# A change to a kernel

A Trainium2 kernel in raw Bass. Each change is traced through the code before it is run; then its result is given, and at the end why.

## The inputs

From the reference program:

~~~python
D_MODEL = 1024
BATCH = 1
SEQ = 512
DEPTH = 2
DEC_BATCH = 8
DEC_SEQ = 8
PAST_LEN = 256
PAGE_SIZE = 128
EPS = 1e-6
DN_HEADS = 4
DN_HEAD_DIM = 128
DN_WIDTH = DN_HEADS * DN_HEAD_DIM
CONV_WIDTH = 4
DN_CHUNK = 64
SWA_GROUPS = ((128, 1), (512, 4), (2048, 16))
N_SWA_GROUPS = len(SWA_GROUPS)
SWA_HEADS = 4
SWA_HEAD_DIM = 64
SWA_WIDTH = N_SWA_GROUPS * SWA_HEADS * SWA_HEAD_DIM
SWA_OUT = SWA_HEADS * SWA_HEAD_DIM
SWA_BLOCK = 128
ROPE_THETA = 10000.0
POOL_WINDOWS = (2, 4, 8, 16)
N_POOL_GROUPS = len(POOL_WINDOWS)
POOL_GROUP = 384
POOL_WIDTH = N_POOL_GROUPS * POOL_GROUP
POOL_BUF = max(POOL_WINDOWS) - 1
N_BRANCH = 3
IN_SIZES = (3 * DN_WIDTH, DN_WIDTH, DN_HEADS, DN_HEADS, 3 * SWA_WIDTH, POOL_WIDTH, N_BRANCH * D_MODEL)
IN_COLS = sum(IN_SIZES)
PEER_KEYS = 128
PEER_EXPERTS = PEER_KEYS * PEER_KEYS
PEER_HEADS = 8
PEER_TOPK = 16
PEER_DKEY = 256
PEER_BLOCK = 128
kernel_name = "hybrid_deltanet_dilated_pool_peer_step"
~~~

The reference program's inputs, by name, type and shape:

~~~text
x_prompt: float32 [1, 512, 1024]
x_sample: float32 [8, 8, 1024]
state_delta: float32 [2, 8, 4, 128, 128]
state_conv: float32 [2, 8, 3, 1536]
cache_win0: float32 [2, 8, 128, 2, 4, 64]
cache_win1: float32 [2, 8, 256, 2, 4, 64]
cache_win2: float32 [2, 8, 256, 2, 4, 64]
state_pool: float32 [2, 8, 15, 1536]
norm_mix: float32 [2, 1024]
w_in: float32 [2, 1024, 8968]
conv_w: float32 [2, 4, 1536]
a_log: float32 [2, 4]
dt_bias: float32 [2, 4]
dn_norm: float32 [2, 128]
w_pool: float32 [2, 4, 384, 384]
pool_scale: float32 [2, 1536]
w_branch: float32 [2, 2304, 1024]
w_out: float32 [2, 1024, 1024]
norm_ffn: float32 [2, 1024]
peer_query: float32 [2, 1024, 2048]
peer_subkeys: float32 [2, 2, 128, 128]
peer_up: float32 [2, 16384, 1024]
peer_down: float32 [2, 16384, 1024]
norm_final: float32 [1024]
~~~

## The kernel

This version passes the check below. Parts that the changes do not touch are left out, as marked.

~~~python
import math
import numpy as np
from contextlib import ExitStack
import concourse.bass as bass
from concourse import mybir
F32 = mybir.dt.float32
U32 = mybir.dt.uint32
ALU = mybir.AluOpType
ACT = mybir.ActivationFunctionType
AX = mybir.AxisListType
D = 1024
DEPTH = 2
SEQ, NB, NT = 512, 8, 8
PAST = 256
EPS = 1e-6
H, HD = 4, 128
QKV = 3 * H * HD
CONV = 4
GROUPS = ((128, 1), (512, 4), (2048, 16))
SLOTS, SD = 4, 64
SW = len(GROUPS) * SLOTS * SD
POOLS = (2, 4, 8, 16)
PG = 384
PW = len(POOLS) * PG
PBUF = max(POOLS) - 1
C_Z, C_AB, C_B = QKV, QKV + 512, QKV + 512 + 2 * H
C_U = C_B + 3 * SW
C_G = C_U + PW
IN_COLS = C_G + 3 * D
KEYS, PH, TOPK = 128, 8, 16
EXPERTS = KEYS * KEYS
NQ = PH * 2
P = 128
TILES = 5
KT = D // P
NS = NB * NT
TOK = SEQ + NS
HALF = TOK // 2
ROWS = [P, P, P, P, NS]
LEVELS = 7
_names = {}
def fresh(name):
    _names[name] = _names.get(name, 0) + 1
    return f"{name}_{_names[name]}"
# ... lines 45 to 47 left out
CONST = {}
# ... lines 49 to 52 left out
    CONST[_name] = (_at, _n)
# ... lines 54 to 56 left out
def constants():
# ... lines 58 to 74 left out
    for _, dil in GROUPS[1:]:
# ... lines 76 to 81 left out
    for _, dil in GROUPS[1:]:
        seg.append((PAST + t - np.arange(PAST)[None]) % dil == 0)
    for _, dil in GROUPS:
# ... lines 85 to 91 left out
    cnt = [1.0 / np.minimum(float(w), np.arange(16) + 1.0) for w in POOLS]
    put("count", np.tile(np.stack(cnt)[None], (P, 1, 1)))
# ... lines 94 to 97 left out
class Semaphores:
    def __init__(self, make, keep):
        self.loaded = make("loaded")
        self.loaded2 = make("loaded2")
        self.loaded3 = make("loaded3")
        self.map0 = make("map0")
        self.map1 = make("map1")
# ... lines 105 to 113 stand in the diff
        self.link_pool = make("link_pool")
        self.pe_a = make("pe_a")
        self.pe_b = make("pe_b")
        self.pe_c = make("pe_c")
        self.pe_d = make("pe_d")
        self.pe_e = make("pe_e")
        self.act_a = make("act_a")
        self.act_b = make("act_b")
        self.act_c = make("act_c")
        self.act_d = make("act_d")
        self.act_e = make("act_e")
        self.dve_a = make("dve_a")
        self.dve_b = make("dve_b")
        self.dve_c = make("dve_c")
        self.dve_d = make("dve_d")
        self.dve_e = make("dve_e")
        self.pool_a = make("pool_a")
# ... lines 131 to 133 left out
        self.filled = make("filled")
# ... lines 135 to 144 left out
        self.gate_in = make("gate_in")
# ... lines 146 to 162 left out
        self.normed = make("normed")
        self.turned = make("turned")
        self.out_done = make("out_done")
        self.st_scaled = make("st_scaled")
# ... lines 167 to 172 stand in the diff
        self.gate_stored = [keep(f"gate_stored{i}") for i in range(GATE_OUT)]
# ... lines 174 to 179 stand in the diff
    def __call__(self, ins):
        ins.then_inc(self.sem, 1)
        self.n += 1
        self.eng.wait_ge(self.sem, self.base + self.n)
def bc(ap, dim, n):
    v = ap.unsqueeze(dim)
    shape = list(v.shape)
    shape[dim] = n
    return v.broadcast_to(shape)
def table(g, name, rows=P):
    o, n = CONST[name]
    return g.consts[0:rows, o:o + n]
def ident(g, rows=P):
    return table(g, "ident", rows)[:, 0:rows]
def layer(ap, l):
    names = " ".join(f"d{i}" for i in range(len(ap.shape) - 1))
    first = names.split(" ")[0]
    return ap[bass.ds(l, 1)].rearrange(f"a {names} -> (a {first}) {names[len(first) + 1:]}")
def clear_semaphores(nc, g):
    with nc.Block() as block:
        @block.gpsimd
# ... lines 201 to 211 stand in the diff
                sp.dma_start(gam[:], gamma.broadcast_to([P, D])).then_inc(s.loaded, 16)
                for to, src in sources:
                    sp.dma_start(to, src).then_inc(s.loaded3, 16)
                if sources:
                    sp.wait_ge(s.loaded3, 16 * len(sources))
# ... lines 217 to 271 left out
        last = nc.tensor.matmul(part_b(g, u), weights(k), rhs(k)[:, HALF:TOK], start=k == 0, stop=k == nk - 1)
    last.then_inc(done, 1)
def part_a(g, u):
    return g.ps[:, u % BANKS_A, 0:HALF]
def part_b(g, u):
    return g.ps[:, BANKS_A + u % BANKS_B, 0:HALF]
def part_b_prompt(g, u):
    return part_b(g, u)[:, 0:SEQ - HALF]
def part_b_samples(g, u):
    return part_b(g, u)[:, SEQ - HALF:HALF].rearrange("p (b j) -> p b j", b=NB)
def load_slabs(sp, g, ring, sources, ahead=0):
    slab = (g.s.slab0, g.s.slab1)
    for i, src in enumerate(sources):
# ... lines 285 to 290 left out
def slab_ready(eng, g, i, ahead=0):
    if i >= ahead:
        eng.wait_ge((g.s.slab0, g.s.slab1)[i % 2], 16 * ((i - ahead) // 2 + 1))
def slab_view(ring, i, nk, w):
    return ring[:, i % 2, 0:nk * w].rearrange("p (k c) -> p k c", k=nk)
def rows_of(w):
    return w.rearrange("(k p) c -> p k c", p=P)
# ... lines 298 to 320 stand in the diff
    wab = sb("wab", [P, KT, 8])
    ext, tail = sb("ext", [P, 12, EXT]), sb("tail", [P, 12, 27])
    vrows, old, new = sb("vrows", [61, P]), sb("old", [24, QKV]), sb("new", [27, QKV])
    sq, rn = sb("sq", [P, 4, TOK]), sb("rn", [P, NORMED, TOK])
    ones = g.ones
    samples = ext[:, :, EXT_S:EXT].rearrange("p c (b j) -> p c b j", b=NB)
# ... lines 327 to 376 left out
        def _(pool):
            nc.gpsimd.memset(ext[:, :, 0:CONV - 1], 0.0).then_inc(s.filled, 1)
            nc.gpsimd.memset(ab[:], 0.0).then_inc(s.filled, 1)
# ... lines 380 to 481 left out
    qT = lambda n, h: cc[:, h, cols(n)]
# ... lines 483 to 491 left out
    units = [unit for step in steps for unit in step]
# ... lines 493 to 716 left out
    sq, rn, junk = kbg[:, 2, 0:H * NS], kbg[:, 3, 0:H * NS], kbg[:, 3, H * NS:H * NS + HD]
# ... lines 718 to 925 left out
            def means(n):
                dve.wait_ge(s.squared, n + 1)
                link(nc.vector.tensor_scalar(mean[:, n], mean[:, n], 1.0 / HD, EPS, ALU.mult, ALU.add))
                nc.vector.reciprocal(mean[:, n], mean[:, n]).then_inc(s.mean_in, 1)
# ... lines 930 to 984 left out
GATE_UNITS = 3 * KT
GATE_RING = 3
GATE_OUT = 2
class Gates:
    def __init__(self, nc, g, t, l, sb):
        self.nc, self.g, self.l = nc, g, l
        self.w = rows_of(layer(t["w_in"], l))
        self.rows = layer(t["gate_rows"], l)
        self.ring, self.out = sb("gate_ring", [P, GATE_RING, KT, P]), sb("gate_out", [P, GATE_OUT, TOK])
    def load(self, eng, i):
        j, b = divmod(i, 3)
        c = C_G + b * D + j * P
        eng.dma_start(self.ring[:, i % GATE_RING], self.w[:, :, c:c + P]).then_inc(self.g.s.gate_weights[i % GATE_RING], 16)
# ... lines 998 to 1002 left out
    def project(self, pe, v):
        nc, g, s = self.nc, self.g, self.g.s
        i, at = v // 2, v % 2 * HALF
# ... lines 1006 to 1013 left out
    def copy(self, act, v):
        g, s = self.g, self.g.s
        i, at = v // 2, v % 2 * HALF
        if v % 2 == 0 and (self.l or i >= GATE_OUT):
            act.wait_ge(s.gate_stored[i % GATE_OUT], 16 * (self.l * (GATE_UNITS // GATE_OUT) + i // GATE_OUT))
# ... lines 1019 to 1042 stand in the diff
    s = g.s
    ring = sb("ring", [P, 2, KT * WB])
    qk = sb("qk", [P, TILES, 2 * SW])
    tmp = sb("tmp", [P, 2, 4 * 24 * 32])
# ... lines 1047 to 1052 left out
    def store_rows(eng, kv, done):
        count = 0
        for i in range(3):
            src = lambda n: (qk[0:ROWS[n], n, SW + i * 256:SW + (i + 1) * 256], value(n)[:, i * 256:(i + 1) * 256])[kv]
# ... lines 1057 to 1067 left out
        def _(sp):
            load_slabs(sp, g, ring, [rows_of(w_in)[:, :, C_B + i * WB:C_B + (i + 1) * WB] for i in range(6)])
            sp.wait_ge(s.dve_a, 2 * TILES)
            sp.wait_ge(s.stored, store_rows(sp, 0, s.stored))
# ... lines 1072 to 1147 left out
def window_prompt(nc, g, l, vals, qkT, gates, sb):
    s = g.s
    sc, pT = sb("sc", [P, 2, 1280]), sb("pT", [P, 2, 10, P])
    stat = sb("stat", [P, 2, 4])
    units = [(n, h) for n in range(4) for h in range(SLOTS)]
    qT = lambda n, i, h: qkT[(h % 2) * SD:(h % 2 + 1) * SD, 2 * i + h // 2, cols(n)]
    kTt = lambda m0, m1, i, h: qkT[(h % 2) * SD:(h % 2 + 1) * SD, 6 + 2 * i + h // 2, m0 * P:m1 * P]
    def segments(n):
        out, at = [], 0
# ... lines 1157 to 1163 left out
    with nc.Block() as block:
        @block.gpsimd
        def _(pool):
            for i in range(len(units)):
                gates.store(pool, i)
            pool.wait_ge(s.values_stored, (l + 1) * VALUE_STORES)
# ... lines 1170 to 1233 left out
        def _(dve):
# ... lines 1235 to 1255 left out
            for u in range(len(units)):
# ... lines 1257 to 1259 left out
                dve.wait_ge(s.act_a, u + 1)
                link(nc.vector.reciprocal(stat[:, u % 2, 3:4], stat[:, u % 2, 2:3]))
                nc.vector.tensor_scalar(sc[:, u % 2, 0:w], sc[:, u % 2, 0:w], stat[:, u % 2, 3:4], None, ALU.mult).then_inc(s.dve_b, 1)
                if u:
# ... lines 1264 to 1270 stand in the diff
    apart = sb("apart", [P, 6, NB, 2, NT])
    sT = sb("sT", [P, 20, NS])
    sc, pT, stat = sb("sc", [NS, 2, 832]), sb("pT", [P, 2, 8, NS]), sb("stat", [NS, 2, 4])
# ... lines 1274 to 1280 left out
    with nc.Block() as block:
        @block.gpsimd
        def _(pool):
            for i in range(done, GATE_UNITS):
                gates.store(pool, i)
            for i in range(GATE_OUT):
                pool.wait_ge(s.gate_stored[i], 16 * (l + 1) * (GATE_UNITS // GATE_OUT))
        @block.sync
        def _(sp):
            for b in range(NB):
                if b >= RING:
                    sp.wait_ge(s.act_a, 3 * (b - RING + 1))
                for i, (j0, j1) in enumerate(((0, 1), (1, 3), (3, 5))):
                    sp.dma_start(kc[:, b % RING, j0:j1], caches[i][b, 0:(j1 - j0) * P, 0].rearrange("(m p) c -> p m c", p=P)
# ... lines 1295 to 1300 stand in the diff
                pe.wait_ge(key_rows[b % RING], 48 * (b // RING + 1))
                for q in range(3):
                    if b:
                        pe.wait_ge(s.act_a, 3 * (b - 1) + q + 1)
# ... lines 1305 to 1396 left out
        def _(dve):
# ... lines 1398 to 1418 left out
            for h in range(SLOTS):
# ... lines 1420 to 1423 left out
                nc.vector.tensor_scalar(sc[:, h % 2], sc[:, h % 2], stat[:, h % 2, 3:4], None, ALU.mult).then_inc(s.dve_d, 1)
                dve.wait_ge(s.pe_e, h + 1)
                r = (h % 2) * SD
                nc.vector.tensor_copy(g.ob[r:r + SD, h // 2, SEQ:TOK], g.ps[r:r + SD, 1 + h % 2, 0:NS]).then_inc(s.dve_c, 1)
# ... lines 1428 to 1605 stand in the diff
                pe.wait_ge(s.loaded, 16)
                pe.wait_ge(s.dve_b, KT)
                for u in range(8):
# ... lines 1609 to 1616 left out
                for k in range(KT):
                    for i in range(2):
                        last = nc.tensor.matmul(g.ps[i * NS:(i + 1) * NS, 4, :], merged[:, k, cols(4)], w_out[:, k, i * 512:(i + 1) * 512],
                                                start=k == 0, stop=k == KT - 1)
                last.then_inc(s.pe_b, 1)
# ... lines 1622 to 1636 stand in the diff
                    dve.wait_ge(s.dve_a, u + 1)
                    if b:
                        link(nc.vector.tensor_tensor(merged[:, j, :], merged[:, j, :], term[:], ALU.add))
# ... lines 1640 to 1654 left out
        parts, at = [], 0
        for shape in ((KT, TOK), (3, KT, P), (2, P), (2, P)):
# ... lines 1657 to 1661 left out
        self.hT, self.ring, self.keys, self.keysT = parts
class Router:
    def __init__(self, nc, g, sb, sc, sc0, ids, gates):
        self.nc, self.g, self.sc, self.sc0, self.ids, self.gates = nc, g, sc, sc0, ids, gates
        self.top, self.at = sb("top", [P, 2, TOPK]), sb("at", [P, 2, TOPK], U32)
# ... lines 1667 to 1707 left out
        gt = self.gates[self.chosen(n, h)]
        if i >= 2:
            act.wait_ge(s.gate_ready, i - 1)
        self.nc.scalar.activation(gt, gt, ACT.Exp, accum_out=self.den[0:r, i % 2, 0:1]).then_inc(s.gate_exp, 1)
    def normalise(self, dve, link, n, h):
        v, s, r, i = self.nc.vector, self.g.s, ROWS[n], n * PH + h
        gt = self.gates[self.chosen(n, h)]
# ... lines 1715 to 1717 left out
GROUP = 2
DIAGS = 8
CHOICES = PH * TOPK
# ... lines 1721 to 1723 left out
STEP = TOPK // GROUP
EARLY, LATE = 8, 4
PLACES = EARLY + LATE
EXTENDED = 13 * EARLY
Q_RING = 3
# ... lines 1729 to 1735 left out
TURN = [PLACE[:q].count(PLACE[q]) for q in range(PAIRS)]
def score_expert_stage(nc, g, t, l, rows, sc, sc0, ids, gates, router, late, w_q, sb):
    s = g.s
# ... lines 1739 to 1745 stand in the diff
    unit_ring = (s.slab0, s.slab1, s.map0)
    heads = [(n, h) for n in range(TILES) for h in range(PH)]
    slots = {}
# ... lines 1749 to 1924 left out
def build(nc, t, o):
    with ExitStack() as ctx:
        g = State()
        sb = lambda name, shape, dt=F32: ctx.enter_context(nc.sbuf_tensor(fresh(name), shape, dt))
        numbers = []
        def keep(name):
            return ctx.enter_context(nc.semaphore(name))
        def make(name):
            sem = keep(name)
            numbers.append(sem.num)
            return sem
        g.s = Semaphores(make, keep)
        numbers.sort()
        g.runs, first = [], numbers[0]
        for a, b in zip(numbers, numbers[1:] + [None]):
            if b != a + 1:
                g.runs.append((first, a))
                first = b
        s = g.s
# ... lines 1944 to 1949 stand in the diff
            def _(sp):
                sp.dma_start(g.consts[:], t["consts"]).then_inc(s.loaded, 16)
                sp.dma_start(g.x[:, 0:4, :], t["x_prompt"][0].rearrange("(n p) d -> p n d", p=P)).then_inc(s.loaded, 16)
                sp.dma_start(g.x[0:NS, 4, :], t["x_sample"].rearrange("b t d -> (b t) d")).then_inc(s.loaded, 16)
                sp.wait_ge(s.loaded, 48)
            @block.gpsimd
            def _(pool):
                nc.gpsimd.memset(g.ones[:], 1.0).then_inc(s.filled, 1)
                nc.gpsimd.memset(g.before[:], 0.0).then_inc(s.filled, 1)
# ... lines 1959 to 1986 stand in the diff
                    sp.dma_start(o["y_p"][0].rearrange("(n p) d -> p n d", p=P), rows[:, 0:4, :]).then_inc(s.stored, 16)
                    sp.dma_start(o["y_s"].rearrange("b t d -> (b t) d"), rows[0:NS, 4, :]).then_inc(s.stored, 16)
                    sp.wait_ge(s.stored, 32)
# ... lines 1990 to 1993 left out
def win(i, prompt):
    rows = min(GROUPS[i][0], SEQ if prompt else PAST + NT)
# ... lines 1996 to 2010 left out
    t["gate_rows"] = nc.dram_tensor("gate_rows", (DEPTH, GATE_UNITS, P, TOK), F32, kind="Internal").ap()
# ... lines 2012 to 2015 left out
~~~

## The check

Each version is built for the chip and then run in the instruction-level simulator with its race detector on. The run must end, and the outputs must be finite and agree with the reference within bounds. A version can fail by a data race, a semaphore race, a deadlock, NaN or inf, wrong values, a read of memory that it has not written, or a refusal by the build. The simulator fills memory that was never written with NaN and refuses most reads of bytes that still belong to an earlier tile.

## Change 1, to the kernel above

~~~diff
--- before.py
+++ after.py
@@ -105,9 +105,6 @@
         self.slab0 = make("slab0")
         self.slab1 = make("slab1")
         self.slab_free = make("slab_free")
-        self.gate_rows_in0 = make("gate_rows_in0")
-        self.gate_rows_in1 = make("gate_rows_in1")
-        self.gate_rows_in2 = make("gate_rows_in2")
         self.stored = make("stored")
         self.link_act = make("link_act")
         self.link_dve = make("link_dve")
@@ -167,6 +164,8 @@
         self.ab_read = make("ab_read")
         self.banks_read = make("banks_read")
         self.stored2 = keep("stored2")
+        self.pool_slab = keep("pool_slab")
+        self.merge_in = [keep(f"merge_in{i}") for i in range(MERGE_RING)]
         self.gate_weights = [keep(f"gate_weights{i}") for i in range(GATE_RING)]
         self.gate_sum = keep("gate_sum")
         self.gate_copied = keep("gate_copied")
@@ -174,6 +173,18 @@
         self.pair = [keep(f"pair{i}") for i in range(PLACES)]
 class State:
     pass
+AT_MIX, AT_LATE, AT_WORK = 0, 8192, 16384
+AT_OC = AT_WORK + 16384
+class Room:
+    def __init__(self, nc, at, end):
+        self.nc, self.at, self.end = nc, at, end
+    def __call__(self, name, shape, dt=F32):
+        at = self.at
+        self.at += -(-4 * math.prod(shape[1:]) // 32) * 32
+        assert self.at <= self.end, (name, self.at - self.end)
+        return self.nc.alloc_sbuf_tensor_at(fresh(name), shape, dt, offset=at)
+    def above(self):
+        return Room(self.nc, self.at, self.end)
 class Link:
     def __init__(self, eng, sem):
         self.eng, self.sem, self.n, self.base = eng, sem, 0, 0
@@ -201,11 +212,10 @@
         def _(pool):
             for first, last in g.runs:
                 pool.sem_clear(range(first, last + 1))
-def norm_stage(nc, g, gamma, rows, transposed=True, sources=()):
+def norm_stage(nc, g, gamma, rows, sb, transposed=True, sources=()):
     s = g.s
-    with ExitStack() as ctx:
-        sb = lambda name, shape: ctx.enter_context(nc.sbuf_tensor(fresh(name), shape, F32))
-        gam, junk, ss = sb("gam", [P, D]), sb("junk", [P, D]), sb("ss", [P, 8])
+    gam, junk, ss = sb("gam", [P, D]), sb("junk", [P, D]), sb("ss", [P, 8])
+    if True:
         with nc.Block() as block:
             @block.sync
             def _(sp):
@@ -298,23 +308,20 @@
 EXT = CONV - 1 + SEQ + NB * (CONV - 1 + NT)
 EXT_S = CONV - 1 + SEQ
 def delta_stage(nc, g, t, o, l):
-    s = g.s
     w_in = layer(t["w_in"], l)
-    with ExitStack() as ctx:
-        sb = lambda name, shape, dt=F32, c=ctx: c.enter_context(nc.sbuf_tensor(fresh(name), shape, dt))
-        zT, cc = sb("zT", [P, 4, TOK]), sb("cc", [P, 12, TOK])
-        vecs, ab = sb("vecs", [P, 64]), sb("ab", [P, TILES, 8])
-        heads, gb = sb("heads", [P, 8]), sb("gb", [P, TILES, 8])
-        with ExitStack() as inner:
-            ring = sb("ring", [P, 2, 4096], F32, inner)
-            slabs = [rows_of(w_in)[:, :, i * 512:(i + 1) * 512] for i in range(4)]
-            with ExitStack() as first:
-                norm_stage(nc, g, t["norm_mix"][bass.ds(l, 1)], sb("rows", [P, TILES, D], F32, first),
-                           sources=[(slab_view(ring, i, KT, 512), slabs[i]) for i in range(2)])
-            delta_in(nc, g, t, o, l, w_in, zT, cc, vecs, ab, heads, ring, slabs, lambda n, sh: sb(n, sh, F32, inner))
-        clear_semaphores(nc, g)
-        with ExitStack() as inner:
-            delta_chunks(nc, g, t, o, l, zT, cc, vecs, ab, heads, gb, lambda n, sh: sb(n, sh, F32, inner))
+    sb = g.space(AT_LATE)
+    zT, cc = sb("zT", [P, 4, TOK]), sb("cc", [P, 12, TOK])
+    vecs, ab = sb("vecs", [P, 64]), sb("ab", [P, TILES, 8])
+    heads, gb = sb("heads", [P, 8]), sb("gb", [P, TILES, 8])
+    inner, chunks = sb.above(), sb.above()
+    ring = inner("ring", [P, 2, 4096])
+    slabs = [rows_of(w_in)[:, :, i * 512:(i + 1) * 512] for i in range(4)]
+    first = inner.above()
+    norm_stage(nc, g, t["norm_mix"][bass.ds(l, 1)], first("rows", [P, TILES, D]), first,
+               sources=[(slab_view(ring, i, KT, 512), slabs[i]) for i in range(2)])
+    delta_in(nc, g, t, o, l, w_in, zT, cc, vecs, ab, heads, ring, slabs, inner)
+    clear_semaphores(nc, g)
+    delta_chunks(nc, g, t, o, l, zT, cc, vecs, ab, heads, gb, chunks)
 NORMED = 2 * H
 def delta_in(nc, g, t, o, l, w_in, zT, cc, vecs, ab, heads, ring, slabs, sb):
     s = g.s
@@ -1019,24 +1026,19 @@
         act.wait_ge(s.gate_sum, self.l * 2 * GATE_UNITS + v + 1)
         self.nc.scalar.copy(self.out[:, i % GATE_OUT, at:at + HALF], g.ps[:, 7, 0:HALF]).then_inc(s.gate_copied, 1)
 def window_stage(nc, g, t, o, l):
-    s = g.s
     w_in = layer(t["w_in"], l)
-    with ExitStack() as ctx:
-        sb = lambda name, shape, c=ctx: c.enter_context(nc.sbuf_tensor(fresh(name), shape, F32))
-        vals_s, qkT_s = sb("vals_s", [P, SW]), sb("qkT_s", [P, 12, NS])
-        gates = Gates(nc, g, t, l, sb)
-        with ExitStack() as prompt:
-            vals = sb("vals", [P, 4, SW], prompt)
-            qkT = sb("qkT", [P, 12, SEQ], prompt)
-            with ExitStack() as inner:
-                window_in(nc, g, t, o, l, w_in, vals, vals_s, qkT, qkT_s, gates, lambda n, sh: sb(n, sh, inner))
-            clear_semaphores(nc, g)
-            with ExitStack() as inner:
-                window_prompt(nc, g, l, vals, qkT, gates, lambda n, sh: sb(n, sh, inner))
-            clear_semaphores(nc, g)
-        with ExitStack() as inner:
-            window_samples(nc, g, t, l, vals_s, qkT_s, gates, lambda n, sh: sb(n, sh, inner))
-        clear_semaphores(nc, g)
+    late, sb = g.space(AT_LATE), g.space(AT_WORK)
+    qkT = late("qkT", [P, 12, SEQ])
+    vals_s, qkT_s = late("vals_s", [P, SW]), late("qkT_s", [P, 12, NS])
+    gates = Gates(nc, g, t, l, sb)
+    samples = sb.above()
+    vals = sb("vals", [P, 4, SW])
+    window_in(nc, g, t, o, l, w_in, vals, vals_s, qkT, qkT_s, gates, sb.above())
+    clear_semaphores(nc, g)
+    window_prompt(nc, g, l, vals, qkT, gates, sb.above())
+    clear_semaphores(nc, g)
+    window_samples(nc, g, t, l, vals_s, qkT_s, gates, samples, g.slots(AT_LATE))
+    clear_semaphores(nc, g)
 WB = 384
 VALUE_STORES = 16 * 12
 def window_in(nc, g, t, o, l, w_in, vals, vals_s, qkT, qkT_s, gates, sb):
@@ -1264,7 +1266,7 @@
                     last(u - 1)
             last(len(units) - 1)
 RING = 4
-def window_samples(nc, g, t, l, vals_s, qkT_s, gates, sb):
+def window_samples(nc, g, t, l, vals_s, qkT_s, gates, sb, slots):
     s = g.s
     kc, vc = sb("kc", [P, RING, 5, 256]), sb("vc", [P, NB, 5, 256])
     kTc = sb("kTc", [P, 2, 10, P])
@@ -1295,6 +1297,7 @@
                                  ).then_inc(key_rows[b % RING], 16)
             for j, (i, m) in enumerate(tiles):
                 sp.dma_start(vc[:, :, j], caches[i][:, m * P:(m + 1) * P, 1].rearrange("b p c -> p b c")).then_inc(s.loaded2, 16)
+            sp.dma_start(pool_slab(slots, 0), pool_weights(t, l, 0)).then_inc(s.pool_slab, 16)
         @block.tensor
         def _(pe):
             def keys(b):
@@ -1428,178 +1431,253 @@
 UP = PBUF + SEQ
 US = PBUF + NT
 UW = UP + NB * US
-def pool_stage(nc, g, t, o, l, oc):
+POOL_UNITS = PW // P
+POOL_ORDER = list(reversed(range(POOL_UNITS)))
+POOL_SLABS = POOL_UNITS // 4
+SLOT = 4096
+def pool_weights(t, l, i):
+    c = C_U + (POOL_SLABS - 1 - i) * 512
+    return rows_of(layer(t["w_in"], l))[:, :, c:c + 512]
+def pool_slab(slots, i):
+    return slots[i % 2][:].rearrange("p (k c) -> p k c", k=KT)
+def pool_stage(nc, g, t, o, l, oc, slots, merge):
     s = g.s
-    w_in = layer(t["w_in"], l)
-    with ExitStack() as ctx:
-        sb = lambda name, shape: ctx.enter_context(nc.sbuf_tensor(fresh(name), shape, F32))
-        ring, wp = sb("ring", [P, 2, 4096]), sb("wp", [P, 2, 3, PG])
-        ext, sums, spare = sb("ext", [P, 2, 3, UW]), sb("sums", [P, 3, UW]), sb("spare", [P, 3, UW])
-        diff = sb("diff", [P, 2, 3, TOK])
-        old, tail = sb("old", [NB * PBUF, PW]), sb("tail", [P, 3, PBUF + NS])
-        new = sb("new", [PBUF + NS, PW])
-        smp = lambda i, c: ext[:, i, c, UP:UW].rearrange("p (b j) -> p b j", b=NB)
-        pool_p, pool_s = layer(o["pool_p"], l), layer(o["pool_s"], l)
-        G = len(POOLS)
+    sb, high = g.space(AT_WORK), g.space(AT_OC + PW // P * TOK)
+    wp, ext = sb("wp", [P, 2, 3, PG]), sb("ext", [P, 2, 3, UW])
+    sums, spare = sb("sums", [P, 2, UW]), sb("spare", [P, 2, UW])
+    diff = sb("diff", [P, 2, 3, TOK])
+    tail = sb("tail", [P, 2, 3, PBUF + NS])
+    new, old = high("new", [PBUF + NS, PW]), high("old", [NB * PBUF, PW])
+    smp = lambda i, c: ext[:, i, c, UP:UW].rearrange("p (b j) -> p b j", b=NB)
+    pool_p, pool_s = layer(o["pool_p"], l), layer(o["pool_s"], l)
+    G = len(POOLS)
+    maps_in = (s.map0, s.map1)
+    group = lambda k: G - 1 - k
+    unit = lambda p: divmod(POOL_ORDER[p], 3)
+    bank_a = lambda p: g.ps[:, p % 2, 0:HALF]
+    bank_b = lambda p: g.ps[:, 2 + p % 2, 0:HALF]
+    map_bank = lambda m: g.ps[:, 4 + m % 3, 0:HALF]
+    with nc.Block() as block:
+        @block.sync
+        def _(sp):
+            sp.dma_start(old[:], layer(t["state_pool"], l).rearrange("b j c -> (b j) c")).then_inc(s.loaded, 16)
+            sp.dma_start(pool_slab(slots, 1), pool_weights(t, l, 1)).then_inc(s.slab0, 16)
+            for k in range(2):
+                sp.dma_start(wp[:, k], rows_of(layer(t["w_pool"], l)[group(k)])).then_inc(maps_in[k], 16)
+            sp.dma_start(pool_s[:, 0:PBUF - NT], layer(t["state_pool"], l)[:, NT:PBUF]).then_inc(s.stored, 16)
+            sp.wait_ge(s.slab_free, 1)
+            sp.dma_start(pool_slab(slots, 2), pool_weights(t, l, 2)).then_inc(s.slab1, 16)
+            sp.wait_ge(s.pe_d, 6)
+            sp.dma_start(wp[:, 0], rows_of(layer(t["w_pool"], l)[group(2)])).then_inc(maps_in[0], 16)
+            sp.wait_ge(s.slab_free, 2)
+            merge.load(sp, 0)
+            sp.wait_ge(s.pe_d, 12)
+            sp.dma_start(wp[:, 1], rows_of(layer(t["w_pool"], l)[group(3)])).then_inc(maps_in[1], 16)
+            sp.wait_ge(s.slab_free, 3)
+            merge.load(sp, 1)
+            merge.load(sp, 2)
+            sp.wait_ge(s.act_c, G)
+            sp.dma_start(pool_p[0], new[0:PBUF]).then_inc(s.stored, 16)
+            for b in range(NB):
+                sp.dma_start(pool_s[b, PBUF - NT:], new[PBUF + b * NT:PBUF + (b + 1) * NT]).then_inc(s.stored, 16)
+            sp.wait_ge(s.stored, 16 * (2 + NB))
+        @block.gpsimd
+        def _(pool):
+            for i in range(2):
+                nc.gpsimd.memset(ext[:, i, :, 0:PBUF], 0.0).then_inc(s.filled, 1)
+            pool.wait_ge(s.filled, 2)
+            for k in range(G):
+                i = k % 2
+                pool.wait_ge(s.dve_a, 6 * k + 6)
+                if k >= 2:
+                    pool.wait_ge(s.pe_c, k - 1)
+                nc.gpsimd.tensor_copy(tail[:, i, :, 0:PBUF], ext[:, i, :, UP - PBUF:UP]).then_inc(s.pool_a, 1)
+                nc.gpsimd.tensor_copy(tail[:, i, :, PBUF:].rearrange("p c (b j) -> p c b j", b=NB),
+                                      ext[:, i, :, UP:UW].rearrange("p c (b j) -> p c b j", b=NB)[:, :, :, PBUF:]).then_inc(s.pool_a, 1)
+        @block.tensor
+        def _(pe):
+            def old_rows(k):
+                gi = group(k)
+                if k:
+                    pe.wait_ge(s.act_c, k - 1)
+                else:
+                    pe.wait_ge(s.loaded, 16)
+                for c in range(3):
+                    last = nc.tensor.transpose(g.ps[:, 7, c * 120:(c + 1) * 120], old[:, (3 * gi + c) * P:(3 * gi + c + 1) * P],
+                                               ident(g, 120))
+                last.then_inc(s.pe_b, 1)
+            def tails(k):
+                pe.wait_ge(s.pool_a, 2 * k + 2)
+                pe.wait_ge(s.dve_b, min(k + 2, G))
+                for c in range(3):
+                    last = nc.tensor.transpose(g.ps[0:PBUF + NS, 7, c * P:(c + 1) * P], tail[:, k % 2, c, :], ident(g))
+                last.then_inc(s.pe_c, 1)
+            def maps(k):
+                pe.wait_ge(maps_in[k % 2], 16 * (k // 2 + 1))
+                pe.wait_ge(s.dve_c, 3 * k + 3)
+                for c in range(3):
+                    for a in range(2):
+                        m = 6 * k + 2 * c + a
+                        if m >= 3:
+                            pe.wait_ge(s.act_d, m - 2)
+                        for i in range(3):
+                            last = nc.tensor.matmul(map_bank(m), wp[:, k % 2, i, c * P:(c + 1) * P],
+                                                    diff[:, k % 2, i, a * HALF:(a + 1) * HALF], start=i == 0, stop=i == 2)
+                        last.then_inc(s.pe_d, 1)
+            def raw(p):
+                u = POOL_ORDER[p]
+                w = pool_slab(slots, p // 4)
+                if p == 0:
+                    pe.wait_ge(s.pool_slab, 16 * (l + 1))
+                elif p % 4 == 0:
+                    pe.wait_ge((s.slab1, s.slab0)[p // 4 % 2], 16)
+                if p >= 2:
+                    pe.wait_ge(s.act_a, p - 1)
+                    pe.wait_ge(s.dve_a, 2 * (p - 1))
+                for k in range(KT):
+                    weights = w[:, k, (u % 4) * P:(u % 4 + 1) * P]
+                    nc.tensor.matmul(bank_a(p), weights, g.hT[:, k, 0:HALF], start=k == 0, stop=k == KT - 1)
+                    last = nc.tensor.matmul(bank_b(p), weights, g.hT[:, k, HALF:TOK], start=k == 0, stop=k == KT - 1)
+                last.then_inc(s.pe_a, 1)
+                if p % 4 == 3:
+                    pe.wait_ge(s.pe_a, p + 1)
+                    pe.sem_inc(s.slab_free, 1)
+            for k in range(G):
+                raw(3 * k)
+                if k == 0:
+                    old_rows(0)
+                else:
+                    tails(k - 1)
+                raw(3 * k + 1)
+                if k:
+                    maps(k - 1)
+                raw(3 * k + 2)
+                if k + 1 < G:
+                    old_rows(k + 1)
+            tails(G - 1)
+            maps(G - 1)
+        @block.scalar
+        def _(act):
+            def raw(p):
+                k, c = p // 3, unit(p)[1]
+                if k >= 2:
+                    act.wait_ge(s.dve_c, 3 * (k - 1))
+                    act.wait_ge(s.pool_a, 2 * (k - 1))
+                act.wait_ge(s.pe_a, p + 1)
+                nc.scalar.copy(ext[:, k % 2, c, PBUF:PBUF + HALF], bank_a(p)).then_inc(s.act_a, 1)
+            def rows(k):
+                gi = group(k)
+                act.wait_ge(s.pe_c, k + 1)
+                nc.scalar.copy(new[:, gi * PG:(gi + 1) * PG], g.ps[0:PBUF + NS, 7, 0:PG]).then_inc(s.act_c, 1)
+            def scale(k):
+                for c in range(3):
+                    u = 3 * group(k) + c
+                    for a in range(2):
+                        m = 6 * k + 2 * c + a
+                        act.wait_ge(s.pe_d, m + 1)
+                        nc.scalar.mul(oc[:, u, a * HALF:(a + 1) * HALF], map_bank(m), g.pscale[:, u:u + 1]).then_inc(s.act_d, 1)
+            for k in range(G):
+                raw(3 * k)
+                if k:
+                    rows(k - 1)
+                raw(3 * k + 1)
+                if k:
+                    scale(k - 1)
+                raw(3 * k + 2)
+            rows(G - 1)
+            scale(G - 1)
+        @block.vector
+        def _(dve):
+            link = Link(dve, s.link_dve)
+            o_c, _ = CONST["count"]
+            def old_rows(k):
+                dve.wait_ge(s.pe_b, k + 1)
+                if k >= 2:
+                    dve.wait_ge(s.pool_a, 2 * (k - 1))
+                nc.vector.tensor_copy(ext[:, k % 2, :, UP:UW].rearrange("p c (b j) -> p c b j", b=NB)[:, :, :, 0:PBUF],
+                                      g.ps[:, 7, 0:360].rearrange("p (c b j) -> p c b j", c=3, b=NB)).then_inc(s.dve_b, 1)
+            def raw(p):
+                k, c = p // 3, unit(p)[1]
+                dve.wait_ge(s.pe_a, p + 1)
+                nc.vector.tensor_copy(ext[:, k % 2, c, PBUF + HALF:UP], bank_b(p)[:, 0:SEQ - HALF]).then_inc(s.dve_a, 1)
+                nc.vector.tensor_copy(smp(k % 2, c)[:, :, PBUF:], bank_b(p)[:, SEQ - HALF:HALF].rearrange("p (b j) -> p b j", b=NB)
+                                      ).then_inc(s.dve_a, 1)
+            def means(p):
+                k, (gi, c) = p // 3, unit(p)
+                w, e, d = POOLS[gi], ext[:, k % 2, c], diff[:, k % 2, c]
+                dve.wait_ge(s.act_a, p + 1)
+                dve.wait_ge(s.dve_a, 2 * p + 2)
+                dve.wait_ge(s.dve_b, k + 1)
+                dve.wait_ge(s.filled, 2)
+                src, other, span = sums[:, p % 2], spare[:, p % 2], 2
+                link(nc.vector.tensor_tensor(src[:, 1:UW], e[:, 1:UW], e[:, 0:UW - 1], ALU.add))
+                while span < w:
+                    link(nc.vector.tensor_tensor(other[:, 2 * span - 1:UW], src[:, 2 * span - 1:UW], src[:, span - 1:UW - span], ALU.add))
+                    src, other, span = other, src, 2 * span
+                if k >= 2:
+                    dve.wait_ge(s.pe_d, 6 * (k - 1))
+                link(nc.vector.scalar_tensor_tensor(out=d[:, 0:SEQ], in0=src[:, PBUF:UP], scalar=1.0 / w, in1=e[:, PBUF:UP],
+                                                    op0=ALU.mult, op1=ALU.subtract))
+                nc.vector.scalar_tensor_tensor(out=d[:, SEQ:TOK].rearrange("p (b j) -> p b j", b=NB),
+                                               in0=src[:, UP:UW].rearrange("p (b j) -> p b j", b=NB)[:, :, PBUF:], scalar=1.0 / w,
+                                               in1=smp(k % 2, c)[:, :, PBUF:], op0=ALU.mult, op1=ALU.subtract).then_inc(s.link_dve, 1)
+                link.n += 1
+                cnt = g.consts[:, o_c + gi * 16:o_c + (gi + 1) * 16]
+                link(nc.vector.tensor_tensor(d[:, 0:16], src[:, PBUF:PBUF + 16], cnt, ALU.mult))
+                nc.vector.tensor_tensor(d[:, 0:16], d[:, 0:16], e[:, PBUF:PBUF + 16], ALU.subtract).then_inc(s.dve_c, 1)
+            for p in range(POOL_UNITS):
+                raw(p)
+                if p == 0:
+                    old_rows(0)
+                means(p)
+                if p % 3 == 2 and p + 1 < POOL_UNITS:
+                    old_rows(p // 3 + 1)
+    clear_semaphores(nc, g)
+BRANCHES = ((4, 0), (2, 4), (12, 6))
+MERGE_RING = 3
+class Merge:
+    def __init__(self, g, t, l, slots):
+        self.g, self.l, self.slots = g, l, slots
+        self.w_b, self.logits = rows_of(layer(t["w_branch"], l)), layer(t["gate_rows"], l)
+    def slot(self, j):
+        return self.slots[(1, 0, 2)[j % MERGE_RING]]
+    def weights(self, j):
+        return self.slot(j)[:, 0:18 * P].rearrange("p (k c) -> p k c", k=18)
+    def gate(self, j):
+        return self.slot(j)[:, 18 * P:18 * P + 3 * TOK].rearrange("p (b c) -> p b c", b=3)
+    def load(self, sp, j):
+        sem = self.g.s.merge_in[j % MERGE_RING]
+        sp.dma_start(self.weights(j), self.w_b[:, :, j * P:(j + 1) * P]).then_inc(sem, 16)
+        sp.dma_start(self.gate(j), self.logits[3 * j:3 * j + 3].rearrange("b p c -> p b c")).then_inc(sem, 16)
+    def loaded(self, eng, j):
+        uses = len(range(j % MERGE_RING, KT, MERGE_RING))
+        eng.wait_ge(self.g.s.merge_in[j % MERGE_RING], 32 * (self.l * uses + j // MERGE_RING + 1))
+def merge_stage(nc, g, t, l, oc, merge):
+    s = g.s
+    w_o = rows_of(layer(t["w_out"], l))
+    src = (g.oa, g.ob, oc)
+    sb = g.space(AT_WORK)
+    merged, w_out, term = sb("merged", [P, KT, TOK]), sb("w_out", [P, KT, D]), sb("term", [P, TOK])
+    units = [(j, b) for j in range(KT) for b in range(3)]
+    if True:
         with nc.Block() as block:
             @block.sync
             def _(sp):
-                sp.dma_start(old[:], layer(t["state_pool"], l).rearrange("b j c -> (b j) c")).then_inc(s.loaded, 16)
-                sp.dma_start(pool_s[:, 0:PBUF - NT], layer(t["state_pool"], l)[:, NT:PBUF]).then_inc(s.stored, 16)
-                load_slabs(sp, g, ring, [rows_of(w_in)[:, :, C_U + i * 512:C_U + (i + 1) * 512] for i in range(3)])
-                for gi in range(G):
-                    if gi >= 2:
-                        sp.wait_ge(s.pe_d, 3 * (gi - 1))
-                    sp.dma_start(wp[:, gi % 2], rows_of(layer(t["w_pool"], l)[gi])).then_inc((s.map0, s.map1)[gi % 2], 16)
-                sp.wait_ge(s.act_c, G)
-                sp.dma_start(pool_p[0], new[0:PBUF]).then_inc(s.stored, 16)
-                for b in range(NB):
-                    sp.dma_start(pool_s[b, PBUF - NT:], new[PBUF + b * NT:PBUF + (b + 1) * NT]).then_inc(s.stored, 16)
-                sp.wait_ge(s.stored, 16 * (2 + NB))
-            @block.gpsimd
-            def _(pool):
-                for i in range(2):
-                    nc.gpsimd.memset(ext[:, i, :, 0:PBUF], 0.0).then_inc(s.filled, 1)
-            @block.tensor
-            def _(pe):
-                def maps(gi):
-                    pe.wait_ge((s.map0, s.map1)[gi % 2], 16 * (gi // 2 + 1))
-                    pe.wait_ge(s.dve_c, gi + 1)
-                    for c in range(3):
-                        u = 3 * gi + c
-                        if u:
-                            pe.wait_ge(s.act_d, 2 * u)
-                        for k in range(3):
-                            nc.tensor.matmul(g.ps[:, 6, :], wp[:, gi % 2, k, c * P:(c + 1) * P], diff[:, gi % 2, k, 0:SEQ],
-                                             start=k == 0, stop=k == 2)
-                            last = nc.tensor.matmul(g.ps[:, 7, 0:NS], wp[:, gi % 2, k, c * P:(c + 1) * P], diff[:, gi % 2, k, SEQ:TOK],
-                                                    start=k == 0, stop=k == 2)
-                        last.then_inc(s.pe_d, 1)
-                pe.wait_ge(s.loaded, 16)
-                for gi in range(G):
-                    if gi:
-                        pe.wait_ge(s.dve_b, gi)
-                    for c in range(3):
-                        last = nc.tensor.transpose(g.ps[:, 5, c * 120:(c + 1) * 120], old[:, (3 * gi + c) * P:(3 * gi + c + 1) * P],
-                                                   ident(g, 120))
-                    last.then_inc(s.pe_b, 1)
-                    for u in range(3 * gi, 3 * gi + 3):
-                        if u % 4 == 0:
-                            slab_ready(pe, g, u // 4)
-                        w = slab_view(ring, u // 4, KT, 512)
-                        project(nc, g, pe, u, lambda k: w[:, k, (u % 4) * P:(u % 4 + 1) * P], lambda k: g.hT[:, k, :], KT,
-                                s.pe_a, s.act_a, s.dve_a)
-                        if u % 4 == 3:
-                            pe.wait_ge(s.pe_a, u + 1)
-                            pe.sem_inc(s.slab_free, 1)
-                    pe.wait_ge(s.dve_b, gi + 1)
-                    for c in range(3):
-                        last = nc.tensor.transpose(g.ps[0:PBUF + NS, 5, c * P:(c + 1) * P], tail[:, c, :], ident(g))
-                    last.then_inc(s.pe_c, 1)
-                    pe.wait_ge(s.act_c, gi + 1)
-                    if gi:
-                        maps(gi - 1)
-                maps(G - 1)
-            @block.scalar
-            def _(act):
-                def scale(gi):
-                    for c in range(3):
-                        u = 3 * gi + c
-                        act.wait_ge(s.pe_d, u + 1)
-                        nc.scalar.mul(oc[:, u, 0:SEQ], g.ps[:, 6, :], g.pscale[:, u:u + 1]).then_inc(s.act_d, 1)
-                        nc.scalar.mul(oc[:, u, SEQ:TOK], g.ps[:, 7, 0:NS], g.pscale[:, u:u + 1]).then_inc(s.act_d, 1)
-                for gi in range(G):
-                    if gi >= 2:
-                        act.wait_ge(s.dve_c, gi - 1)
-                    for u in range(3 * gi, 3 * gi + 3):
-                        act.wait_ge(s.pe_a, u + 1)
-                        nc.scalar.copy(ext[:, gi % 2, u % 3, PBUF:PBUF + HALF], part_a(g, u)).then_inc(s.act_a, 1)
-                    act.wait_ge(s.pe_c, gi + 1)
-                    nc.scalar.copy(new[:, gi * PG:(gi + 1) * PG], g.ps[0:PBUF + NS, 5, 0:PG]).then_inc(s.act_c, 1)
-                    if gi:
-                        scale(gi - 1)
-                scale(G - 1)
-            @block.vector
-            def _(dve):
-                link = Link(dve, s.link_dve)
-                for gi, w in enumerate(POOLS):
-                    i = gi % 2
-                    e = ext[:, i]
-                    dve.wait_ge(s.pe_b, gi + 1)
-                    for c in range(3):
-                        link(nc.vector.tensor_copy(smp(i, c)[:, :, 0:PBUF],
-                                                   g.ps[:, 5, c * 120:(c + 1) * 120].rearrange("p (b j) -> p b j", b=NB)))
-                    for u in range(3 * gi, 3 * gi + 3):
-                        dve.wait_ge(s.pe_a, u + 1)
-                        nc.vector.tensor_copy(ext[:, i, u % 3, PBUF + HALF:UP], part_b_prompt(g, u)).then_inc(s.dve_a, 1)
-                        nc.vector.tensor_copy(smp(i, u % 3)[:, :, PBUF:], part_b_samples(g, u)).then_inc(s.dve_a, 1)
-                    dve.wait_ge(s.act_a, 3 * gi + 3)
-                    dve.wait_ge(s.dve_a, 6 * gi + 6)
-                    dve.wait_ge(s.filled, 2)
-                    for c in range(3):
-                        link(nc.vector.tensor_copy(tail[:, c, PBUF:].rearrange("p (b j) -> p b j", b=NB), smp(i, c)[:, :, PBUF:]))
-                    nc.vector.tensor_copy(tail[:, :, 0:PBUF], e[:, :, UP - PBUF:UP]).then_inc(s.dve_b, 1)
-                    link(nc.vector.tensor_tensor(sums[:, :, 1:UW], e[:, :, 1:UW], e[:, :, 0:UW - 1], ALU.add))
-                    src, span = sums, 2
-                    while span < w:
-                        dst = spare if src is sums else sums
-                        link(nc.vector.tensor_tensor(dst[:, :, 2 * span - 1:UW], src[:, :, 2 * span - 1:UW],
-                                                     src[:, :, span - 1:UW - span], ALU.add))
-                        src, span = dst, 2 * span
-                    if gi >= 2:
-                        dve.wait_ge(s.pe_d, 3 * (gi - 1))
-                    d = diff[:, i]
-                    link(nc.vector.scalar_tensor_tensor(out=d[:, :, 0:SEQ], in0=src[:, :, PBUF:UP], scalar=1.0 / w,
-                                                        in1=e[:, :, PBUF:UP], op0=ALU.mult, op1=ALU.subtract))
-                    o_c, _ = CONST["count"]
-                    cnt = g.consts[:, o_c + gi * 16:o_c + (gi + 1) * 16]
-                    link(nc.vector.tensor_tensor(d[:, :, 0:16], src[:, :, PBUF:PBUF + 16], bc(cnt, 1, 3), ALU.mult))
-                    link(nc.vector.tensor_tensor(d[:, :, 0:16], d[:, :, 0:16], e[:, :, PBUF:PBUF + 16], ALU.subtract))
-                    for c in range(3):
-                        last = nc.vector.scalar_tensor_tensor(
-                            out=d[:, c, SEQ:TOK].rearrange("p (b j) -> p b j", b=NB),
-                            in0=src[:, c, UP:UW].rearrange("p (b j) -> p b j", b=NB)[:, :, PBUF:], scalar=1.0 / w,
-                            in1=smp(i, c)[:, :, PBUF:], op0=ALU.mult, op1=ALU.subtract)
-                        if c < 2:
-                            link(last)
-                    last.then_inc(s.dve_c, 1)
-    clear_semaphores(nc, g)
-BRANCHES = ((4, 0), (2, 4), (12, 6))
-MERGE_RING = 3
-def merge_stage(nc, g, t, l, oc):
-    s = g.s
-    w_b, w_o, logits = rows_of(layer(t["w_branch"], l)), rows_of(layer(t["w_out"], l)), layer(t["gate_rows"], l)
-    src = (g.oa, g.ob, oc)
-    with ExitStack() as ctx:
-        sb = lambda name, shape: ctx.enter_context(nc.sbuf_tensor(fresh(name), shape, F32))
-        merged, w_out = sb("merged", [P, KT, TOK]), sb("w_out", [P, KT, D])
-        ring, gate = sb("ring", [P, MERGE_RING, 18, P]), sb("gate", [P, MERGE_RING, 3, TOK])
-        term = sb("term", [P, TOK])
-        units = [(j, b) for j in range(KT) for b in range(3)]
-        weights, gate_in = (s.slab0, s.slab1, s.map0), (s.gate_rows_in0, s.gate_rows_in1, s.gate_rows_in2)
-        with nc.Block() as block:
-            @block.sync
-            def _(sp):
-                for j in range(KT):
-                    r = j % MERGE_RING
-                    if j >= MERGE_RING:
-                        sp.wait_ge(s.pe_a, 3 * (j - MERGE_RING + 1))
-                    sp.dma_start(ring[:, r], w_b[:, :, j * P:(j + 1) * P]).then_inc(weights[r], 16)
-                    if j >= MERGE_RING:
-                        sp.wait_ge(s.dve_a, 3 * (j - MERGE_RING + 1))
-                    sp.dma_start(gate[:, r], logits[3 * j:3 * j + 3].rearrange("b p c -> p b c")).then_inc(gate_in[r], 16)
-                    if j == MERGE_RING - 1:
-                        sp.dma_start(w_out[:], w_o).then_inc(s.loaded, 16)
+                sp.dma_start(w_out[:], w_o).then_inc(s.loaded, 16)
+                for j in range(MERGE_RING, KT):
+                    sp.wait_ge(s.pe_a, 3 * (j - MERGE_RING + 1))
+                    sp.wait_ge(s.dve_a, 3 * (j - MERGE_RING + 1))
+                    merge.load(sp, j)
             @block.tensor
             def _(pe):
                 for u, (j, b) in enumerate(units):
                     if b == 0:
-                        pe.wait_ge(weights[j % MERGE_RING], 16 * (j // MERGE_RING + 1))
+                        merge.loaded(pe, j)
                     if u >= 2:
                         pe.wait_ge(s.dve_a, u - 1)
                     nk, k0 = BRANCHES[b]
                     for k in range(nk):
-                        w = ring[:, j % MERGE_RING, k0 + k, :]
+                        w = merge.weights(j)[:, k0 + k, :]
                         nc.tensor.matmul(g.ps[:, u % 2, 0:HALF], w, src[b][:, k, 0:HALF], start=k == 0, stop=k == nk - 1)
                         last = nc.tensor.matmul(g.ps[:, 2 + u % 2, 0:HALF], w, src[b][:, k, HALF:TOK], start=k == 0, stop=k == nk - 1)
                     last.then_inc(s.pe_a, 1)
@@ -1622,15 +1700,15 @@
             @block.scalar
             def _(act):
                 for j in range(KT):
-                    act.wait_ge(gate_in[j % MERGE_RING], 16 * (j // MERGE_RING + 1))
-                    nc.scalar.activation(gate[:, j % MERGE_RING], gate[:, j % MERGE_RING], ACT.Sigmoid).then_inc(s.act_a, 1)
+                    merge.loaded(act, j)
+                    nc.scalar.activation(merge.gate(j), merge.gate(j), ACT.Sigmoid).then_inc(s.act_a, 1)
             @block.vector
             def _(dve):
                 link = Link(dve, s.link_dve)
                 for u, (j, b) in enumerate(units):
                     dve.wait_ge(s.act_a, j + 1)
                     dve.wait_ge(s.pe_a, u + 1)
-                    to, gt = (merged[:, j, :] if b == 0 else term[:]), gate[:, j % MERGE_RING, b]
+                    to, gt = (merged[:, j, :] if b == 0 else term[:]), merge.gate(j)[:, b]
                     nc.vector.tensor_tensor(to[:, 0:HALF], gt[:, 0:HALF], g.ps[:, u % 2, 0:HALF], ALU.mult).then_inc(s.link_dve, 1)
                     link.n += 1
                     nc.vector.tensor_tensor(to[:, HALF:TOK], gt[:, HALF:TOK], g.ps[:, 2 + u % 2, 0:HALF], ALU.mult).then_inc(s.dve_a, 1)
@@ -1739,7 +1817,7 @@
     table_rows = t["peer"].rearrange("l e d -> (l e) d")
     groups = [COUNT[n] // GROUP for n in range(TILES)]
     landed = lambda q: 16 * (l * USES[PLACE[q]] + TURN[q] + 1)
-    early, qT = sb("early", [P, EARLY, 2 * D]), sb("qT", [P, 2, TOK])
+    early, qT = g.space(AT_WORK)("early", [P, EARLY, 2 * D]), sb("qT", [P, 2, TOK])
     dot, gel, weight = (sb(name, [P, 2, GROUP]) for name in ("dot", "gel", "weight"))
     diag = sb("diag", [P, DIAGS, P])
     place = lambda q: early[:, PLACE[q]] if PLACE[q] < EARLY else late.places[:, PLACE[q] - EARLY]
@@ -1944,6 +2022,10 @@
         g.consts, g.ones = sb("consts_sb", [P, N_CONST]), sb("ones", [P, P])
         g.x, g.pscale = sb("x", [P, TILES, D]), sb("pscale", [P, PW // P])
         g.before = sb("before", [P, 1])
+        floor, top = nc.sbuf_base, nc.sbuf_top
+        floor = -(-floor // 32) * 32
+        g.space = lambda at: Room(nc, floor + 4 * at, top)
+        g.slots = lambda at: [g.space(at + i * SLOT)("slot", [P, SLOT]) for i in range(2)]
         g.ps = ctx.enter_context(nc.psum_tensor("ps", [P, 8, 512], F32))
         with nc.Block() as block:
             @block.sync
@@ -1959,28 +2041,29 @@
                 pool.wait_ge(s.filled, 2)
         clear_semaphores(nc, g)
         for l in range(DEPTH):
-            with ExitStack() as mix:
-                sbm = lambda name, shape: mix.enter_context(nc.sbuf_tensor(fresh(name), shape, F32))
-                g.hT = sbm("hT", [P, KT, TOK])
-                g.oa, g.ob = sbm("oa", [P, H, TOK]), sbm("ob", [P, 2, TOK])
-                delta_stage(nc, g, t, o, l)
-                window_stage(nc, g, t, o, l)
-                oc = sbm("oc", [P, PW // P, TOK])
-                pool_stage(nc, g, t, o, l, oc)
-                merge_stage(nc, g, t, l, oc)
-            with ExitStack() as ffn:
-                sbf = lambda name, shape, dt=F32: ffn.enter_context(nc.sbuf_tensor(fresh(name), shape, dt))
-                rows, ids, gates = sbf("rows", [P, TILES, D]), sbf("ids", [P, TILES, CHOICES], U32), sbf("gates", [P, TILES, CHOICES])
-                sc, sc0 = sbf("sc", [P, TILES - 1, NQ, KEYS]), sbf("sc", [P, 2, 2, KEYS])
-                router = Router(nc, g, sbf, sc, sc0, ids, gates)
-                late = Late(sbf("late", [P, LATE * 2 * D]))
-                g.hT = late.hT
-                w_q = lambda u: rows_of(layer(t["peer_query"], l))[:, :, u * P:(u + 1) * P]
-                norm_stage(nc, g, t["norm_ffn"][bass.ds(l, 1)], rows, sources=[(late.ring[:, u], w_q(u)) for u in range(Q_RING)])
-                score_expert_stage(nc, g, t, l, rows, sc, sc0, ids, gates, router, late, w_q, sbf)
+            mix = g.space(AT_MIX)
+            g.hT = mix("hT", [P, KT, TOK])
+            g.oa, g.ob = mix("oa", [P, H, TOK]), mix("ob", [P, 2, TOK])
+            delta_stage(nc, g, t, o, l)
+            window_stage(nc, g, t, o, l)
+            oc = g.space(AT_OC)("oc", [P, PW // P, TOK])
+            slots = g.slots(AT_LATE)
+            merge = Merge(g, t, l, slots + [g.space(AT_MIX)("slot", [P, SLOT])])
+            pool_stage(nc, g, t, o, l, oc, slots, merge)
+            merge_stage(nc, g, t, l, oc, merge)
+            ffn = g.space(AT_OC)
+            rows, ids, gates = ffn("rows", [P, TILES, D]), ffn("ids", [P, TILES, CHOICES], U32), ffn("gates", [P, TILES, CHOICES])
+            sc, sc0 = g.space(AT_MIX)("sc", [P, TILES - 1, NQ, KEYS]), ffn("sc", [P, 2, 2, KEYS])
+            router = Router(nc, g, ffn, sc, sc0, ids, gates)
+            late = Late(g.space(AT_LATE)("late", [P, LATE * 2 * D]))
+            g.hT = late.hT
+            w_q = lambda u: rows_of(layer(t["peer_query"], l))[:, :, u * P:(u + 1) * P]
+            norm_stage(nc, g, t["norm_ffn"][bass.ds(l, 1)], rows, g.space(AT_WORK),
+                       sources=[(late.ring[:, u], w_q(u)) for u in range(Q_RING)])
+            score_expert_stage(nc, g, t, l, rows, sc, sc0, ids, gates, router, late, w_q, ffn)
         with ExitStack() as last:
-            rows = last.enter_context(nc.sbuf_tensor(fresh("rows"), [P, TILES, D], F32))
-            norm_stage(nc, g, t["norm_final"], rows, transposed=False)
+            rows = g.space(AT_LATE)("rows", [P, TILES, D])
+            norm_stage(nc, g, t["norm_final"], rows, g.space(AT_WORK), transposed=False)
             with nc.Block() as block:
                 @block.sync
                 def _(sp):
~~~

### Trace

1. Hunks in order.
 - Semaphores: `gate_rows_in0..2` go; `pool_slab` and `merge_in[3]` are added through `keep`, outside the cleared runs.
 - `Room` and `AT_*`: SBUF tensors at fixed offsets.
 - `norm_stage`, `delta_stage`, `window_stage`: placement by `Room`.
 - `window_samples`: a DMA of pool slab 0 into slot 0.
 - `pool_stage`: rewritten. Groups are reversed; banks 0-1 and 2-3 hold raw halves, 4-6 maps, 7 both kinds of transposes; Pool makes `tail`; the sync engine prefetches merge weights.
 - `Merge` and `merge_stage`: slots are (1, 0, 2), the third over `hT`.
 - Expert stage: `early` at `AT_WORK`.
 - `build`: `g.space`, `g.slots`, new placement of `sc`, `late`, `rows`, `oc`.

2. Placement, in fp32 words. Mix: hT 4608 + oa 2304 + ob 1152 = 8064, under 8192. Window late: 6144 + 768 + 768 = 13680 - 6000 is not the right form; the plain sum is corrected in step 3.

3. Correction: 6144 + 768 + 768 = 7680, so late ends at 15872, under 16384. Pool work: wp 2304, ext 4266, sums 1422, spare 1422, diff 3456, tail 474 = 13344, ending near 29728, under `AT_OC` = 32768. oc ends at 39680, where `high` starts. Merge work: 4608 + 8192 + 576 = 13376, also below oc. FFN: `sc` is 4·16·128 = 8192, exactly up to `AT_LATE`; late is 8192, exactly up to `AT_WORK`; `early` is 16384, exactly up to `AT_OC`. No overlap of live buffers appears. The delta and window totals near the top include left-out tensors and `N_CONST`, so no total can be formed.

4. Does slab 0 overwrite something in `window_samples`? Slot 0 is 8192..12288, inside `qkT`, last used by `window_prompt`, whose block has ended. `vals_s` (14336) and `qkT_s` (15104) lie in slot 1, first loaded in `pool_stage`. PE waits `s.pool_slab, 16 * (l + 1)`, one load per layer on a kept semaphore. Closed.

5. Slabs. p=0 is u=11, columns from C_U + 1024, and `u % 4` = 3: right. p=4 waits `(slab1, slab0)[1]` = slab0, which load 1 increments; p=8 waits slab1, load 2. Slot 0 is reloaded after `slab_free` 1 (p=3 complete). Merge j=0 takes slot 1 after `slab_free` 2 (p=7), j=1 slot 0 and j=2 the hT area after 3 (p=11, last reader of hT). Slot use is 2304 + 1728 = 4032 of 4096. Closed.

6. Merge counts: uses are 3, 3, 2; j=5 in layer 1 waits 32·(2+1+1) = 128, which is the fourth load of ring 2. Reloads wait for `pe_a` and `dve_a` of j-3. `gate_rows` was completed by the `gate_stored` waits in `window_samples`. Closed.

7. Raw banks. PE `raw(p)` waits `act_a` p-1 and `dve_a` 2(p-1), so unit p-2 is read out of both banks. Map bank m waits `act_d` m-2, which is scale m-3. Closed.

8. `ext` reuse. ACT at k=2 waits `dve_c` 3 and `pool_a` 2. DVE `raw(6)` has no pool wait itself, but `old_rows(2)` precedes it on DVE and waits `pool_a` 2. Pool k=0 reads `ext` columns from 512, all written by DVE and covered by `dve_a` 6. `tail` at k=2 waits `pe_c` 1. Closed.

9. DVE means. For w=16, starts are 1, 3, 7, 15, and the result is used from 15. Each sum is waited through `link`; the sample operation increments `link_dve` and `link.n` alike, so the next `link` covers it. `diff` at k=2 waits `pe_d` 6, i.e. `maps(0)`. The last p gives `dve_c` 12, the wait of `maps(3)`. Closed.

10. Bank 7, by PE order: raw(0), old_rows(0), raw(1), raw(2), old_rows(1), raw(3), tails(0), raw(4), maps(0), raw(5), old_rows(2), and so on. Is each old content read before the next write?
 - `tails(0)` waits `dve_b` 2: both old-row copies are done.
 - `old_rows(2)` waits `act_c` 1: `rows(0)` has read tails(0). `tails(1)` waits `dve_b` 3. `old_rows(3)` waits `act_c` 2.
 - `tails(3)` follows `tails(2)` with no `act_c` wait, but `maps(2)` in between waits `act_d` up to 15, reached in `scale(2)`, after `rows(2)` on ACT. The Trainium skill's PSUM page calls ScalarE's queue strict FIFO, so this closes.
 - `old_rows(1)`: its only wait is `pe.wait_ge(s.act_c, k - 1)`, which at k=1 is `act_c >= 0` and holds at once. The previous content is that of `old_rows(0)`, read by DVE: `g.ps[:, 7, 0:360]` with `then_inc(s.dve_b, 1)`. No PE wait on `dve_b` stands before it.

11. Can another wait order that pair? Between the two sets of transposes PE runs raw(1), with no wait, and raw(2), which waits `act_a` 1 and `dve_a` 2. `dve_a` 2 comes from DVE `raw(0)`, and DVE runs `raw(0)` and then `old_rows(0)`, so 2 is reached before the bank-7 copy. `dve_a` 3 would be after the copy, but raw(3), which asks for 4, follows old_rows(1). `act_a` 1 comes from ACT raw(0), which waits only on `pe_a`. The removed code had `if gi: pe.wait_ge(s.dve_b, gi)` here. So the PE write of columns 0:360 of bank 7 and the DVE read of the same columns have no order. The sixteen matmuls of raw(2) make an actual overlap unlikely, but time is not an ordering. The PSUM page requires a semaphore guard per bank and quadrant for these two engines.

12. Deadlock. DVE `old_rows(1)` needs `pe_b` 2, issued before tails(0); `tails(0)` needs `dve_b` 2. ACT `rows(0)` needs `pe_c` 1 before ACT raw(4); PE raw(5) needs `act_a` 4, raw(0..3) only. `maps(0)` at m=3 needs `act_d` 1, after ACT raw(4), whose `pe_a` 5 precedes maps(0). The sync engine waits `pe_d` 6 before `slab_free` 2, in the order PE produces them, and slab 2 is issued earlier. `stored` receives 10 DMAs and waits 160. No cycle.

13. Weighing. Placement, slabs, merge counts, values and progress close. One pair does not: in `pool_stage`, PE `old_rows(1)` overwrites bank 7 while nothing orders it after DVE's copy of `old_rows(0)`. It is met in the first layer's pool stage. A detector that follows semaphore order should report it whatever the timing; only one that looks at real overlap would let it by. The forecast is a data race on PSUM.

Verdict before the run: it fails with a data race (chance of passing: 14 in 100).

### Result

The version read memory that it had not written, or went out of bounds.

~~~text
RuntimeError: Attempt to read data for sbuf tensor slot_3_5593 (id: 68) accessed memory that's potentially conflicting with
  - slot_1_4658 (line 185, 
~~~

## Trying a fix

A read through slot_3 met bytes conflicting with slot_1; the message is cut after line 185. Every `g.slots(AT_LATE)` allocates two new tensors. In layer 0 the call in `window_stage` makes slot_1 and slot_2, and the sync engine loads pool slab 0 into slot_1. The call in `build` makes slot_3 and slot_4 at the same offsets, so `raw(0)` reads slab 0 through slot_3. The semaphore orders the bytes, but they belong to slot_1. The change's two calls set this off. Loader and reader need one handle: returning the list from `window_stage` supplies it and keeps the allocation there. No other printed handoff changes handles. The patch also orders the bank 7 pair of steps 10 and 11, where `old_rows(1)` needs `dve_b` 1.

~~~diff
--- before.py
+++ after.py
@@ -1038,6 +1038,8 @@
     window_prompt(nc, g, l, vals, qkT, gates, sb.above())
     clear_semaphores(nc, g)
-    window_samples(nc, g, t, l, vals_s, qkT_s, gates, samples, g.slots(AT_LATE))
+    slots = g.slots(AT_LATE)
+    window_samples(nc, g, t, l, vals_s, qkT_s, gates, samples, slots)
     clear_semaphores(nc, g)
+    return slots
 WB = 384
 VALUE_STORES = 16 * 12
@@ -1500,4 +1502,5 @@
                 gi = group(k)
                 if k:
+                    pe.wait_ge(s.dve_b, k)
                     pe.wait_ge(s.act_c, k - 1)
                 else:
@@ -2046,7 +2049,6 @@
             g.oa, g.ob = mix("oa", [P, H, TOK]), mix("ob", [P, 2, TOK])
             delta_stage(nc, g, t, o, l)
-            window_stage(nc, g, t, o, l)
+            slots = window_stage(nc, g, t, o, l)
             oc = g.space(AT_OC)("oc", [P, PW // P, TOK])
-            slots = g.slots(AT_LATE)
             merge = Merge(g, t, l, slots + [g.space(AT_MIX)("slot", [P, SLOT])])
             pool_stage(nc, g, t, o, l, oc, slots, merge)
~~~

Slab 0 is now written and read through one tensor in each layer, and the merge loads use the same two handles; offsets and space are unchanged. The added wait cannot deadlock: `dve_b` 1 needs only `pe_b` 1 and DVE `raw(0)`, both fed by earlier PE work. The remaining risk is a fault in the later pool, merge or expert stages, which the stopped run never reached. Chance of passing: 80 in 100.

The patched version passed the check.

The run confirms that the reported fault is gone; the patched version was not run on a chip. The shared handles satisfy the check with the memory operations unchanged, and the new `dve_b` wait cures the bank 7 race. At k = 2 and 3, `tails` already gives that order. No run tested either of the two repairs alone. "the same two handles" falls short: `merge` also loads into a third slot, over `hT`.

## Why change 1 failed

By the check's rule, bytes belong to the tensor that wrote them, even where addresses agree. Before the change `pool_stage` loaded and read its slabs through its own `ring`. Separately, a PE write to PSUM and another engine's read of the same bank and quadrant must be ordered against each other, and where the read takes the earlier content, as in `old_rows`, the write must come after it.

For this fault only the checker objects: both handles name the same bytes, and PE waits `s.pool_slab, 16 * (l + 1)`, the full DMA count that the Trainium skill's DMA page requires. A chip run of it: not run.

The trace in hindsight. Step 4 went wrong. It tested whether slab 0 overwrites `qkT` and whether the wait counts fit, then closed. It went by addresses and did not ask whether the `slots` of `window_samples` and of `pool_stage` are one tensor list; `g.slots` is called at two places and `Room` calls `fresh(name)` each time. The check's rule on bytes of an earlier tile would then have decided it. The counts of step 5 hold, but its close left the same question out. Step 13 repeated that placement and slabs close, and its forecast of a data race named a different failure from the one reported.

Steps 10 and 11 stand as a second fault. What the race detector says of it was not run: `raw(0)`, which reads slab 0, stands before `old_rows(1)` on PE, and the failing run stopped on that read.

To carry over. When a change places tensors at fixed offsets and one part of the code reads bytes that another part wrote, this check needs, for most reads, writer and reader to use the same tensor object, not merely the same address; count the calls of any helper that allocates.
